# A change to a kernel

A Trainium2 kernel in raw Bass. Each change is traced through the code before it is run; then its result is given, and at the end why.

## The inputs

From the reference program:

~~~python
D_MODEL = 1024
BATCH = 1
SEQ = 512
DEPTH = 2
A_HEADS = 4
A_DK = 128
A_DV = 128
A_KD = A_HEADS * A_DK
A_WIDTH = A_HEADS * A_DV
A_CHUNK = 64
B_Q_HEADS = 8
B_KV_HEADS = 2
B_HEAD_DIM = 64
B_WIDTH = B_Q_HEADS * B_HEAD_DIM
B_KV_WIDTH = B_KV_HEADS * B_HEAD_DIM
WINDOW = 128
ROPE_DIM = B_HEAD_DIM // 4
ROPE_THETA = 500000.0
AB_IN_WIDTH = 2 * A_KD + 2 * A_WIDTH + B_WIDTH + 2 * B_KV_WIDTH
AB_OUT_WIDTH = A_WIDTH + B_WIDTH
POOL_WINDOWS = (2, 4, 8, 16)
POOL_GROUPS = 4
POOL_GROUP = D_MODEL // POOL_GROUPS
D_FF = 2816
CONV_WIDTH = 3
N_EVEN = (DEPTH + 1) // 2
N_ODD = DEPTH // 2
ALPHA = (2.0 * DEPTH) ** 0.25
BETA = (8.0 * DEPTH) ** -0.25
LN_EPS = 1e-5
RMS_EPS = 1e-6
F32 = jnp.float32
CTX_LEN = 256
GRID_W = 64
N_EVEN_2 = (DEPTH + 1) // 2
N_ODD_2 = DEPTH // 2
N_MOD = 6
EPS = 1e-6
MIX_WIDTH = D_MODEL
FOURIER_WIDTH = MIX_WIDTH // 2
FOURIER_GROUPS = 4
FOURIER_GROUP_DIM = FOURIER_WIDTH // FOURIER_GROUPS
GLA_HEADS = 4
GLA_DV = GLA_VAL_WIDTH // GLA_HEADS
def setup_inputs(seed=0):
    out = dict(first_inputs(seed))
    for name, value in second_inputs(seed + 1).items():
        if name != "x":
            out[name + "_2"] = value
    return out
def setup_inputs(seed=0):
    import zlib
    import numpy as np
    out = dict(_drawn_inputs(seed))
    spreads = {}
    factors = {'hgrn_norm_g': 8.0,
     'attn_sinks': 8.0,
     'pool_scale': 8.0,
     'ffn_conv_b': 8.0,
     'g_norm_mix_2': 3.739,
     'g_norm_ffn_2': 3.175,
     'g_norm_final_2': 2.723,
     'g_gla_out_2': 7.183,
     'g_q_2': 8.0,
     'g_k_2': 8.0,
     'b_ffn_conv_2': 3.739}
    for name, (base, spread) in spreads.items():
        noise = np.random.default_rng([zlib.crc32(name.encode()), seed]).standard_normal(out[name].shape)
        drawn = base * np.exp(spread * noise) if base else spread * noise
        out[name] = __import__('jax').numpy.asarray(drawn.astype(out[name].dtype))
    for name, factor in factors.items():
        out[name] = (out[name] * factor).astype(out[name].dtype)
    return out
~~~

## The kernel

This version passes the check below. Parts that the changes do not touch are left out, as marked.

~~~python
from contextlib import ExitStack, contextmanager
import numpy as np
import concourse.bass as bass
from concourse import mybir
F32 = mybir.dt.float32
F32R = mybir.dt.float32r
I32 = mybir.dt.int32
U8 = mybir.dt.uint8
ALU = mybir.AluOpType
ACT = mybir.ActivationFunctionType
AX = mybir.AxisListType
P = 128
D = 1024
KD = D // P
CTX, LAT = 256, 512
TALL = CTX + LAT
CHUNK = 128
# ... lines 18 to 20 left out
FG = FT // 2
NMOD = 6 * KD
JW = 192
# ... lines 24 to 26 left out
ROW_OF = {0: 0, 1: 0, 2: 1}
# ... lines 28 to 30 left out
LN_EPS, RMS_EPS, EPS = 1e-5, 1e-6, 1e-6
EPS_COL = {1e-5: "eps5", 1e-6: "eps6"}
NEG = -1.0e30
TWO_PI = 2.0 * np.pi
LATS = slice(CTX, TALL)
# ... lines 36 to 52 left out
    def wait(self, engine, *tickets):
        due = []
        for t in tickets:
            if t is None:
                continue
            value = t.value
            if t.loop is not None and t.loop.closed:
                value += (t.loop.count - 1) * t.loop.strides.get(t.counter.name, 0)
            inside = t.loop is not None and not t.loop.closed
            key = (engine, t.counter.name, inside)
            if self.waited.get(key, -1) >= value:
                continue
            self.waited[key] = value
            if inside:
                value = self.engines[engine].snap(value + t.loop.index * t.loop.strides.get(t.counter.name, 0))
            due.append((t.counter.sem, value))
        for sem, value in due:
            self.engines[engine].wait_ge(sem, value)
# ... lines 71 to 79 left out
    def pe(self, instruction):
        return self.done("pe", instruction)
    def act(self, instruction):
        return self.done("act", instruction)
    def dve(self, instruction):
        return self.done("dve", instruction)
# ... lines 86 to 94 left out
        made = {k: c.value - start[k] for k, c in self.counters.items() if c.value != start[k]}
# ... lines 96 to 99 left out
class Kernel:
    def __init__(self, nc, ctx, ins, out):
        self.nc, self.ins, self.out = nc, ins, out
        self.p = Program(nc, ctx)
        self.tile = 0
        self.loaded, self.low = [None, None], [None, None]
# ... lines 106 to 110 left out
        self.free_ps = [[], []]
        sb = lambda name, shape, dt=F32: ctx.enter_context(nc.sbuf_tensor(name, shape, dt))
# ... lines 113 to 123 left out
        self.mean = sb("mean", [P, LAT])
        self.rstd = sb("rstd", [P, TALL])
        self.coef = sb("coef", [P, 4, 2, KD])
        self.c_act = sb("c_act", [P, 3 * KD])
        self.rows = nc.dram_tensor("mod_rows", (4, 2, 6 * D), F32, kind="Internal").ap()
        self.modulations_done = []
        self.columns_read = None
        self.tmp = [sb(f"tmp{i}", [P, LAT]) for i in range(2)]
        self.ps = ctx.enter_context(nc.psum_tensor("ps", [P, 8, BANK], F32))
        self.x_done = self.h_done = self.coef_read = self.bank_free = self.mods_made = self.rstd_free = None
        self.h_plain = [None] * KD
        self.x_tile, self.tmp_free = [None] * KD, [[], []]
    def col(self, name, i=0, n=1):
        at = SMALL[name][0] + i
        return self.small[:, at:at + n]
# ... lines 139 to 145 left out
        self.loaded[s] = p.done(f"w{s}", nc.sync.dma_start(self.w_raw[s][:, 0:kt * P], at), 16)
    def split_tile(self, s, kt):
        p, nc = self.p, self.nc
        raw, hi, lo = (t[s][:, 0:kt * P] for t in (self.w_raw, self.w_hi, self.w_lo))
        p.wait("act", self.loaded[s], self.free_hl[s])
# ... lines 151 to 164 left out
    def load(self, dst, src, *after):
        p = self.p
        p.wait("sp", *after)
        return p.done("load", self.nc.sync.dma_start(dst, src), 16)
# ... lines 169 to 183 left out
    def run(name, n, kt=KD):
        return [(name, i, kt) for i in range(n)]
# ... lines 186 to 191 left out
class Stream:
    def __init__(self, k, name, first, count, hi, lo, tokens, ready=None):
        self.k, self.name, self.first, self.count, self.kt = k, name, first, count, ORDER[k.tile][2]
        self.hi, self.lo, self.tokens = hi, lo, tokens
        self.ready = list(k.h_ready[:self.kt]) if ready is None else ready
        self.kept = {}
# ... lines 198 to 205 left out
    def product(self, s, low, ps):
        k, p, nc = self.k, self.k.p, self.k.nc
        p.wait("pe", low, *k.free_ps[s])
        wh = k.w_hi[s][:, 0:self.kt * P].rearrange("p (k n) -> p k n", n=P)
        wl = k.w_lo[s][:, 0:self.kt * P].rearrange("p (k n) -> p k n", n=P)
        for c in range(self.kt):
            if self.ready:
                p.wait("pe", self.ready[c])
# ... lines 214 to 218 left out
        self.ready = ()
        product = p.pe(last)
# ... lines 221 to 224 left out
        ps = k.ps[:, 2 * s:2 * s + 2, :]
        product = self.product(s, k.low[s], ps)
# ... lines 227 to 245 left out
        self.made = product
    def take(self, n, s, consume):
        self.k.free_ps[s] = list(consume(n, s, self.k.ps[:, 2 * s:2 * s + 2, :], self.made))
    def run(self, consume, **strides):
        k, p = self.k, self.k.p
        s0, count = k.tile % 2, self.count
        total = {"pe": 2, "act": 2, "dve": 2, "w0": 16, "w1": 16}
        if self.jobs is not None:
            nv = len(self.jobs.vectors)
            for name, n in (("pe", 2), ("act", 2), ("dve", 2 * nv * (KD - POOL_TILES[nv] + 1)), ("m0", 16), ("m1", 16), ("r0", 16), ("r1", 16)):
                total[name] = total.get(name, 0) + n
            total["pool"] = 2 * nv * (2 * POOL_TILES[nv] - 1)
        for name, n in strides.items():
            total[name] = total.get(name, 0) + n
        def tiles(ns):
            for n in ns:
                self.step(n, s0 if n % 2 == 0 else 1 - s0, consume)
        peeled = 3
        passes = (count - 2 * peeled) // 2
        if self.jobs is not None:
            passes = min(passes, (self.jobs.count - peeled) // 2)
        if passes < 2:
            tiles(range(count))
        else:
            tiles(range(peeled))
            with p.repeat(passes, **total) as i:
                carry = lambda t: t and Ticket(t.counter, t.value, p.loop)
                k.free_hl = [carry(t) for t in k.free_hl]
                k.free_w = [carry(t) for t in k.free_w]
                k.free_ps = [[carry(t) for t in ts] for ts in k.free_ps]
                k.low = [carry(t) for t in k.low]
                k.loaded = [carry(t) for t in k.loaded]
                self.kept = {name: carry(t) for name, t in self.kept.items()}
                self.made = carry(self.made)
                if self.jobs is not None:
                    self.jobs.kept = {name: carry(t) for name, t in self.jobs.kept.items()}
                    self.jobs.made = carry(self.jobs.made)
                for u in range(2):
                    self.step(i * 2 + (peeled + u), 1 - s0 if u == 0 else s0, consume)
            k.tile += 2 * passes
            tiles(range(peeled + 2 * passes, count))
        self.take(count - 1, (s0 + count - 1) % 2, consume)
        if self.jobs is not None:
            for n in range(count, self.jobs.count + 2):
                slot = (s0 + n) % 2
                self.jobs.store(n - 2, slot)
                if self.hosted(n, 1):
                    self.jobs.reduce(1 - slot)
            k.modulations_done = self.jobs.read_all()
class Sums:
    def __init__(self, k, tokens, square):
        self.k, self.tokens, self.square, self.count = k, tokens, square, 0
    def add(self, f, written):
# ... lines 299 to 303 left out
        for t0, tn, bank in segments(self.tokens):
            value = k.x[:, f, t0:t0 + tn]
            i = k.next_tmp()
            if self.square:
                p.wait("act", written, *k.tmp_free[i])
# ... lines 309 to 319 left out
        sb = lambda n, shape: ctx.enter_context(k.nc.sbuf_tensor(f"{n}_{name}", shape, F32))
# ... lines 321 to 323 left out
        self.part, self.term = sb("m_part", [P, 2, JW]), sb("m_term", [P, 2, JW])
        self.row = [sb(f"m_row{s}", [1, 2, JW]) for s in range(2)]
class Modulations:
# ... lines 327 to 330 left out
        self.raw, self.part, self.term, self.made = space.raw, space.part, space.term, None
        self.acc, self.row = ([t[:, 0:nv, :] for t in ts] for ts in (space.acc, space.row))
        self.kept = {"stored0": k.p.at("r0"), "stored1": k.p.at("r1")}
        self.after = list(k.modulations_done)
    def fetch(self, j, s, *after):
        k, p = self.k, self.k.p
        first = (self.layer * JOBS) + self.first
        src = k.ins["ada_w" if self.block == 0 else "w_mod"]
# ... lines 339 to 348 left out
    def compute(self, j, s):
        k, p, nc = self.k, self.k.p, self.k.nc
        static = isinstance(j, int)
        ready = [self.kept[f"loaded{s}"], self.kept.get(f"reduced{s}"), k.c_done if static else None]
        c = lambda v, kk: k.c_act[:, v * KD + kk:v * KD + kk + 1]
        made = [None] * len(self.vectors)
        p.wait("pool", *ready, self.made)
        n_pool = POOL_TILES[len(self.vectors)]
        for kk in range(KD - n_pool, KD):
            for i, v in enumerate(self.vectors):
                w, part, term = self.raw[s][:, kk, :], self.part[:, i, :], self.term[:, i, :]
# ... lines 360 to 364 left out
            if kk > KD - n_pool:
                for i in range(len(self.vectors)):
                    part, term = self.part[:, i, :], self.term[:, i, :]
                    p.wait("pool", made[i])
                    made[i] = p.pool(nc.gpsimd.tensor_tensor(part, part, term, ALU.add))
        parts, made = made[-1], [None] * len(self.vectors)
        p.wait("dve", *ready)
# ... lines 372 to 379 left out
        p.wait("dve", parts, *made)
# ... lines 381 to 383 left out
        self.made = made[-1]
        if not static or j + 2 < self.count:
            self.fetch(j + 2, s, self.made)
    def reduce(self, s):
        k, p, nc = self.k, self.k.p, self.k.nc
        p.wait("pe", self.made, self.kept.get(f"taken{s}"), k.ones_set)
# ... lines 390 to 393 left out
    def store(self, j, s):
        k, p, nc = self.k, self.k.p, self.k.nc
        p.wait("act", self.kept[f"reduced{s}"], self.kept[f"stored{s}"])
# ... lines 397 to 400 left out
        rows = k.rows[self.block * 2 + self.layer, :, :].rearrange("v (j n) -> v j n", n=JW)[v0:v0 + len(self.vectors)]
        if isinstance(j, int):
            out = rows[:, self.first + j, :]
        else:
            out = rows[:, bass.ds(nc.sync.snap(j + self.first), 1), :].rearrange("v o n -> v (o n)")
        p.wait("sp", read)
        self.kept[f"stored{s}"] = p.done(
            f"r{s}", nc.sync.dma_start(out.unsqueeze(0), self.row[s][:, :, :]), 16)
        self.stores = [self.kept["stored0"], self.kept["stored1"]]
    def read_all(self):
        return [self.made, *self.stores]
class Stages(Kernel):
    def constants(self):
        p, nc, ins = self.p, self.nc, self.ins
# ... lines 415 to 420 stand in the diff
        p, nc = self.p, self.nc
        p.wait("act", self.consts)
        self.c_done = p.act(nc.scalar.activation(self.c_act[:, :], self.col("c1", 0, 3 * KD), ACT.Silu))
        with ExitStack() as ctx:
            jobs = Modulations(Space(self, ctx, "start"), 0, 0, 0, START_JOBS, [0])
            jobs.start(0)
            for n in range(jobs.count):
                jobs.compute(n, n % 2)
                jobs.reduce(n % 2)
# ... lines 430 to 435 stand in the diff
        mods = self.mods1 if block == 0 else self.mods2
        turn = self.rstd[0:NMOD, 0:2 * P].rearrange("f (v c) -> f v c", v=2)
        rows = self.rows[block * 2 + layer, :, :].rearrange("v (f c) -> v f c", c=P)
        for v in range(nv):
            p.wait("sp", *self.modulations_done, self.rstd_free)
            loaded = p.done("turn", nc.sync.dma_start(turn[0:n, v, :], rows[ROW_OF[vectors[v]], f0:f1, :]), 16)
        p.wait("pe", loaded, self.columns_read)
# ... lines 443 to 445 left out
        self.rstd_free = turned = p.pe(last)
        p.wait("dve", turned, self.consts)
# ... lines 448 to 472 left out
    def residual(self, block, layer, m, tokens, gate=None):
        x_ready = self.x_done
        def consume(n, s, ps, product):
            p, nc = self.p, self.nc
            p.wait("dve", product, x_ready if isinstance(n, int) else None)
            for t0, tn, bank in segments(tokens):
                g = self.mod(block, layer, m, n, seg=bank) if gate is None else gate(n)
                x = self.x[:, n if isinstance(n, int) else bass.ds(n, 1), t0:t0 + tn]
                if not isinstance(n, int):
                    x = x.rearrange("p o t -> p (o t)")
                done = p.dve(nc.vector.scalar_tensor_tensor(x, ps[:, bank, 0:tn], g, x, ALU.mult, ALU.add))
            self.x_done = done
            if self.sums is not None:
                self.due.append((n, done))
            return (done,)
        return consume
    def reciprocal_root(self, r, total, width, eps, made):
        p, nc = self.p, self.nc
        p.wait("act", made, self.rstd_free)
# ... lines 492 to 494 left out
    def coefficients(self, block, layer, m, which, seg):
# ... lines 496 to 499 left out
        p.wait("dve", self.mods_made, self.consts, self.coef_read)
# ... lines 501 to 504 left out
        made = p.dve(nc.vector.tensor_tensor(b, scale, self.col("ln_b", which * KD, KD), ALU.mult))
# ... lines 506 to 510 left out
    def modulated(self, f, t0, tn, xr, seg, made, plain=None):
# ... lines 512 to 515 left out
        p.wait("dve", made, *(self.tmp_free[i] if plain is None else ()))
# ... lines 517 to 523 left out
    def layer_norm(self, which, layer=None, m=None, plain=None):
        p, nc = self.p, self.nc
        t0, tn = CTX, LAT
        mean, r = self.mean[:, :], self.rstd[:, t0:t0 + tn]
        ready = self.coefficients(0, layer, m, which, 1) if m is not None else None
        self.add_sums()
        p.wait("act", self.sums.done)
        made = self.bank_free = p.act(nc.scalar.activation(mean, self.ps[:, 6, 0:tn], ACT.Copy, scale=1.0 / D))
# ... lines 532 to 537 left out
        rstd = self.reciprocal_root(r, self.ps[:, 6, 0:tn], D, LN_EPS, self.sums.done)
        self.sums = None
        p.wait("dve", rstd, ready)
        if m is not None:
            p.wait("pool", ready)
# ... lines 543 to 554 left out
        self.rstd_free = xr
# ... lines 556 to 561 left out
        ready = p.dve(nc.vector.tensor_copy(b, self.mods1[:, 0, 0:KD]))
# ... lines 563 to 568 left out
    def rms_modulate(self, layer, m, gain, tokens):
        p, nc = self.p, self.nc
        for _, _, bank in segments(tokens):
# ... lines 572 to 574 left out
        for t0, tn, bank in segments(tokens):
# ... lines 576 to 578 left out
        for f in range(KD):
            for t0, tn, bank in segments(tokens):
# ... lines 581 to 583 left out
                p.wait("dve", roots[bank], ready, *self.tmp_free[i])
# ... lines 585 to 590 left out
        self.rstd_free = self.coef_read = self.h_done
    def ffn(self, block, layer, tokens, sums, hosting=None):
        p, nc = self.p, self.nc
        with ExitStack() as ctx:
# ... lines 595 to 604 left out
            for half in range(2):
# ... lines 606 to 615 left out
                def convolve(j, part, ps, product, kept):
                    out = conv[part]
                    shifts = ((2, 0), (1, 1), (0, 2)) if block == 0 else ((1, 0), (0, 1), (-1, 2))
                    p.wait("act", product, kept)
# ... lines 620 to 624 left out
                    for d, tap in shifts:
# ... lines 626 to 628 left out
                        for t0, tn, bank in segments(tokens):
                            lo, hi = max(d, 0), tn + min(d, 0)
                            o = out[:, t0 + lo:t0 + hi]
                            last = p.dve(nc.vector.scalar_tensor_tensor(o, ps[:, bank, lo - d:hi - d], taps(j, part, tap),
# ... lines 633 to 635 left out
                def consume(n, s, ps, product):
                    if isinstance(n, int):
                        is_u, j = n % 2 == 0, n // 2
                    else:
                        is_u, j = s == consume.s0, consume.pair
                    if is_u:
                        made = convolve(j, 0, ps, product, up.kept.get("silu"))
                        p.wait("act", made, up.kept.get("gated"))
                        up.kept["silu"] = p.act(nc.scalar.activation(act[:, tall], conv[0][:, tall], ACT.Silu))
                        return (made,)
                    where = j if isinstance(j, int) else bass.ds(j, 1)
                    hi, lo = g_hi[:, where, :], g_lo[:, where, :]
                    if not isinstance(j, int):
                        hi, lo = hi.rearrange("p o t -> p (o t)"), lo.rearrange("p o t -> p (o t)")
                    if block == 1:
                        made = convolve(j, 1, ps, product, up.kept.get("gated"))
                        p.wait("dve", made, up.kept["silu"], up.kept.get("low"))
                        gated = p.dve(nc.vector.tensor_tensor(g[:, tall], act[:, tall], conv[1][:, tall], ALU.mult))
                        read = made
                    else:
                        p.wait("dve", product, up.kept["silu"], up.kept.get("low"))
                        read = gated = p.dve(nc.vector.tensor_tensor(g[:, tall], act[:, tall], ps[:, 1, 0:LAT], ALU.mult))
                    up.kept["gated"] = gated
                    p.wait("act", gated, down_done)
                    high = p.act(nc.scalar.activation(hi, g[:, tall], ACT.Copy))
                    p.wait("dve", high)
                    low = up.kept["low"] = p.dve(nc.vector.tensor_tensor(lo, g[:, tall], hi.bitcast(F32), ALU.subtract))
                    self.g_ready = [*self.g_ready[1:], low]
                    return (read,)
# ... lines 665 to 669 left out
                ready = [self.g_ready[0]] * (FG - 1) + [self.g_ready[1]]
# ... lines 671 to 686 left out
        up.run(consume, act=conv + 2, dve=2 * conv + 2)
    def keep(self, dst, tokens, scale=1.0, func=ACT.Copy):
        t_first = TALL - tokens
        def consume(n, s, ps, product):
            p, nc = self.p, self.nc
            p.wait("act", product, self.z_free if isinstance(n, int) else None)
            for t0, tn, bank in segments(tokens):
                at = dst[:, n if isinstance(n, int) else bass.ds(n, 1), t0 - t_first:t0 - t_first + tn]
                if not isinstance(n, int):
                    at = at.rearrange("p o t -> p (o t)")
                self.z_done = p.act(nc.scalar.activation(at, ps[:, bank, 0:tn], func, scale=scale))
            return (self.z_done,)
        return consume
    def straight(self, name, first, count, tokens, consume, **strides):
        Stream(self, name, first, count, self.h_hi, self.h_lo, tokens).run(consume, **strides)
    def decayed_products(self, steps, att, masks, q, k, combs, diagonal, units, made, zeroed, scale=1.0):
        p, nc = self.p, self.nc
        W = combs[0].shape[1]
        reads = [None, None]
        def prepare(i):
            b, level, backward, mask = steps[i]
# ... lines 708 to 712 left out
            shape = [P, W // (2 * half), half]
# ... lines 714 to 717 left out
            ready = p.dve(nc.vector.tensor_tensor(cc[:, :, right], bb[:, :, right], mid, ALU.subtract))
            p.wait("act", ready)
            decays = p.act(nc.scalar.activation(comb, comb, ACT.Exp, scale=scale))
            p.wait("dve", decays)
            for side, factor in ((left, qq), (right, kk)) if backward else ((left, kk), (right, qq)):
                ready = p.dve(nc.vector.tensor_tensor(cc[:, :, side], cc[:, :, side], factor[:, :, side], ALU.mult))
            return comb, comb, mask, ready
        now = (*diagonal, made)
        for i in range(len(steps) + 1):
# ... lines 727 to 729 left out
            lhs, rhs, mask, ready = now
# ... lines 731 to 733 left out
    def load_masks(self, masks, name, att, after):
# ... lines 735 to 737 left out
        loaded = self.load(wide, self.ins[name], after)
        p.wait("pool", loaded)
# ... lines 740 to 742 left out
    def products_to(self, att, lhs, rhs, units, made, mask):
        p, nc = self.p, self.nc
        last = None
        for b0 in range(0, len(units), 8):
# ... lines 747 to 755 left out
            got = self.ps[:, 4 + 2 * pair:6 + 2 * pair, :].rearrange("p b (i t) -> p (b i) t", t=P)[:, 0:n, :]
            self.att_free[pair] = self.att_done = p.dve(nc.vector.copy_predicated(
                att[:, b0:b0 + n, :], mask.unsqueeze(1).to_broadcast([P, n, P]), got))
        return last
    def even_mixer1(self):
        p, nc, ins = self.p, self.nc, self.ins
        self.z_free = None
        NC = LAT // CHUNK
        with ExitStack() as ctx:
            sb = lambda name, shape, dt=F32: ctx.enter_context(nc.sbuf_tensor(name, shape, dt))
            z = sb("z1", [P, 22, LAT])
            v = sb("v1", [P, NC, 5 * P])
# ... lines 768 to 774 stand in the diff
                self.transposes(v[:, :, f * P:(f + 1) * P], z[:, 17 + f, :], units, self.z_done)
            self.z_done = self.evicted
            zk = z[:, 16:17, :]
            z_done = self.z_done
            self.hgrn(ins, z, v, z_done)
            self.window_attention(ins, z, zk, v, z_done)
            self.sums = Sums(self, LAT, False)
            self.straight("out1", 0, KD, LAT, self.residual(0, 0, 2, LAT), dve=2)
    def hgrn(self, ins, z, v, z_done):
        p, nc = self.p, self.nc
        H, NC = 4, LAT // CHUNK
        W = H * LAT
        with ExitStack() as ctx:
            sb = lambda name, shape, dt=F32: ctx.enter_context(nc.sbuf_tensor(name, shape, dt))
            flat = lambda a, i: a[:, i:i + H, :].rearrange("p h t -> p (h t)")
            q, f, gate = flat(z, 0), flat(z, 4), flat(z, 8)
            k = sb("hk", [P, W])
            b = sb("hb", [P, W])
            comb = sb("hcomb", [P, W])
            att = sb("hatt", [P, H * NC, P])
            kd_t = flat(z, 18).rearrange("p (n c) -> p n c", c=P)
            state = f.rearrange("p (h c v) -> p h c v", h=H, c=NC)
# ... lines 797 to 803 stand in the diff
            made = p.dve(nc.vector.tensor_tensor(e, self.col("lb_raw", 0, H), self.col("lb_raw", 0, H), ALU.subtract))
            p.wait("act", made, z_done)
            made = p.act(nc.scalar.activation(e, e, ACT.Exp))
            p.wait("dve", made)
            made = p.dve(nc.vector.reciprocal(raw, e))
            p.wait("dve", made)
# ... lines 810 to 833 left out
            p.wait("dve", logs, loaded)
# ... lines 835 to 861 left out
            for c in range(NC - 1):
# ... lines 863 to 865 left out
                got = p.pe(last)
                p.wait("dve", got, zero)
# ... lines 868 to 904 left out
    def transposes(self, dst, src, units, made):
        p, nc = self.p, self.nc
        for b0 in range(0, len(units), 8):
# ... lines 908 to 911 left out
            for i, (rows, cols) in enumerate(group):
                last = nc.tensor.matmul(self.ps[:, 4 + 2 * pair + i // 4, (i % 4) * P:(i % 4) * P + rows_n], src[rows, cols],
                                        self.ident[rows, rows], is_transpose=True, start=True, stop=True)
            last = p.pe(last)
            p.wait("act", last)
            n = len(group)
            got = self.ps[:, 4 + 2 * pair:6 + 2 * pair, :].rearrange("p b (i t) -> p (b i) t", t=P)[:, 0:n, 0:rows_n]
            self.att_free[pair] = self.evicted = p.act(nc.scalar.activation(dst[:, b0:b0 + n, 0:rows_n], got, ACT.Copy))
        return last
    def window_attention(self, ins, z, zk, v, z_done):
        p, nc = self.p, self.nc
# ... lines 923 to 995 stand in the diff
                made = p.dve(nc.vector.tensor_reduce(m[:, :], sn, AX.X, ALU.max))
                p.wait("dve", made)
                made = p.dve(nc.vector.tensor_tensor(m[:, :], m[:, :], self.col("sinks", 0, NQ), ALU.max))
                p.wait("dve", made)
                p.dve(nc.vector.tensor_tensor(es[:, :], self.col("sinks", 0, NQ), m[:, :], ALU.subtract))
                made = p.dve(nc.vector.tensor_tensor(sn, sn, m[:, :].unsqueeze(2).to_broadcast([P, NQ, nk]), ALU.subtract))
                p.wait("act", made)
                p.act(nc.scalar.activation(es[:, :], es[:, :], ACT.Exp))
                made = p.act(nc.scalar.activation(sn, sn, ACT.Exp))
                p.wait("dve", made)
                made = p.dve(nc.vector.tensor_reduce(rs[:, :], sn, AX.X, ALU.add))
                p.wait("dve", made)
                made = p.dve(nc.vector.tensor_tensor(rs[:, :], rs[:, :], es[:, :], ALU.add))
# ... lines 1009 to 1038 stand in the diff
    def pool_mixer(self, layer, which):
        p, nc, ins = self.p, self.nc, self.ins
        with ExitStack() as ctx:
            sb = lambda name, shape, dt=F32: ctx.enter_context(nc.sbuf_tensor(name, shape, dt))
            h, recip = sb("pool_h", [P, KD, LAT]), sb("pool_recip", [P, 4, LAT])
            gate, wins = sb("pool_gate", [P, KD]), [sb(f"pool_win{i}", [P, LAT]) for i in range(4)]
            loaded = self.load(recip[:, :, :], ins["recip"], self.x_done)
# ... lines 1046 to 1049 left out
            p.wait("dve", loaded, gated)
            self.sums = Sums(self, LAT, False)
            for f in range(KD):
                p.wait("dve", self.h_plain[f])
                src = h[:, f, :]
                made = wins_free[f % 2]
                for d in range(f // 2 + 1):
                    w = 1 << d
                    dst = wins[d % 2 + 2 * (f % 2)][:, :]
# ... lines 1059 to 1061 left out
                    src = dst
# ... lines 1063 to 1073 left out
    def even_mixer2(self):
        p, nc, ins = self.p, self.nc, self.ins
        T = TALL
# ... lines 1077 to 1094 left out
    def fourier(self, ctx, more, z_done):
        p, nc, ins = self.p, self.nc, self.ins
        sb = lambda name, shape, dt=F32: ctx.enter_context(nc.sbuf_tensor(name, shape, dt))
# ... lines 1098 to 1103 left out
        loaded = self.load(con[:, :, :, :], ins["dft_ctx"])
        done = None
        for g in range(4):
            p.wait("pe", loaded, z_done, done, self.att_free[0], self.att_free[1])
# ... lines 1108 to 1110 left out
            got = p.pe(last)
            p.wait("act", got, done)
            rows = p.act(nc.scalar.activation(a, self.ps[:, 4:7, :].rearrange("p b (i c) -> p (b i) c", c=2 * P), ACT.Copy))
            p.wait("pe", rows)
# ... lines 1115 to 1122 left out
            got = p.pe(last)
            p.wait("act", got, done)
# ... lines 1125 to 1127 left out
        self.h_done = done
        self.att_free = [done, done]
    def gla(self, z, v):
        p, nc, ins = self.p, self.nc, self.ins
        T, H, NC = TALL, 4, TALL // CHUNK
        W = 2 * T
        with ExitStack() as ctx:
# ... lines 1135 to 1142 left out
            reset = sb("greset", [P, T])
# ... lines 1144 to 1148 left out
            loaded, zeroed = self.load_masks(masks, "masks2", att, start)
# ... lines 1150 to 1152 left out
            for d in range(2):
                loga, b0 = logas[d], 4 - 4 * d
                p.wait("pe", loaded, self.h_done, *self.free_ps[0], *self.free_ps[1])
# ... lines 1156 to 1159 left out
                got = p.pe(last)
                p.wait("act", got)
# ... lines 1162 to 1179 left out
            for d in range(2):
# ... lines 1181 to 1183 left out
                p.wait("dve", made, loaded)
# ... lines 1185 to 1187 left out
                if d == 1:
                    p.wait("dve", free)
# ... lines 1190 to 1192 left out
                    p.wait("dve", free)
# ... lines 1194 to 1207 left out
            p.wait("dve", kept)
# ... lines 1209 to 1219 left out
            p.wait("act", kept)
# ... lines 1221 to 1238 left out
            for n in range(NC - 1):
                for d in range(2):
# ... lines 1241 to 1248 left out
                    p.wait("dve", got, stepped[d])
# ... lines 1250 to 1255 left out
            for h in range(H):
# ... lines 1257 to 1268 left out
                p.wait("act", got, read, free_o[h % 2])
# ... lines 1270 to 1272 left out
                for t0, tn, bank in segments(T):
                    i = self.next_tmp()
                    p.wait("act", *self.tmp_free[i])
# ... lines 1276 to 1280 left out
                p.wait("act", summed, self.rstd_free)
# ... lines 1282 to 1293 left out
    def attention(self):
        p, nc, ins = self.p, self.nc, self.ins
        T, NH, NKV, NT = TALL, 8, 2, LAT // P
        NS = T // P
        with ExitStack() as ctx:
# ... lines 1299 to 1324 left out
            for i in range(len(parts) + 1):
                if i < len(parts):
# ... lines 1327 to 1329 left out
                    p.wait("act", z_done, *self.tmp_free[tmp_i])
# ... lines 1331 to 1352 left out
            def rotate(i, b):
                nonlocal roped
                x = parts[i][0]
                p.wait("pe", normed[i], loaded, rotated[b], free_o[b])
                got = p.pe(nc.tensor.matmul(self.ps[:, 6 + b, :], rot[:, :], x, start=True, stop=True))
                p.wait("dve", got, loaded, roped)
# ... lines 1359 to 1371 left out
            def scores(h, t):
                sl, bank = h % 2, 2 * (t % 2)
                p.wait("pe", keys, queries[h], free_bank[t % 2], *self.free_ps[t % 2])
                for i in range(2):
                    last = nc.tensor.matmul(self.ps[:, bank + i, 0:T // 2], q[:, h, t * P:(t + 1) * P],
                                            k[:, h // 4, i * (T // 2):(i + 1) * (T // 2)], start=True, stop=True)
                scored = p.pe(last)
                got = self.ps[:, bank:bank + 2, 0:T // 2]
                sc = s[:, sl, t, :]
                at = slice(sl * NT + t, sl * NT + t + 1)
                p.wait("dve", scored, free_s[sl])
                made = p.dve(nc.vector.tensor_reduce(nm[:, at], got, AX.XY, ALU.max))
                p.wait("dve", made)
                made = p.dve(nc.vector.tensor_scalar(nm[:, at], nm[:, at], -(P ** -0.5), None, ALU.mult))
                p.wait("act", made)
                made = free_bank[t % 2] = p.act(nc.scalar.activation(sc.rearrange("p (i k) -> p i k", i=2), got, ACT.Exp,
                                                scale=P ** -0.5, bias=nm[:, at], accum_out=rs[:, at]))
                p.wait("dve", made)
                made = p.dve(nc.vector.reciprocal(rs[:, at], rs[:, at]))
                p.wait("dve", made)
                probs[sl] = p.dve(nc.vector.tensor_scalar(sc, sc, rs[:, at], None, ALU.mult))
# ... lines 1393 to 1429 left out
        rstd = self.reciprocal_root(self.rstd[:, LATS], self.ps[:, 6, 0:LAT], D, EPS, self.sums.done)
# ... lines 1431 to 1511 left out
        cn, sn = dft(n)
# ... lines 1513 to 1515 left out
    r, col = np.meshgrid(np.arange(LAT // 64), np.arange(64), indexing="ij")
    ang = np.concatenate([r.reshape(-1, 1).astype(np.float32) * inv, col.reshape(-1, 1).astype(np.float32) * inv], -1)
# ... lines 1518 to 1525 left out
    rows, cols = w.shape
# ... lines 1527 to 1536 left out
    parts = {
        "c1": columns(g["c"][0]), "c2": columns(g["c_2"][0]), "cc2": columns(g["c_ctx_2"]),
        "ada_b": columns(g["ada_b"]), "mod_b": columns(g["b_mod_2"]), "ln_g": columns(g["ln_g"]), "ln_b": columns(g["ln_b"]),
        "lb_raw": columns(g["hgrn_lb_raw"]), "norm_g": columns(g["hgrn_norm_g"]), "pool_scale": columns(g["pool_scale"]),
        "fcw": columns(g["ffn_conv_w"]), "fcb": columns(g["ffn_conv_b"]), "gmix": columns(g["g_norm_mix_2"]),
        "gffn": columns(g["g_norm_ffn_2"]), "gfin": columns(g["g_norm_final_2"]), "bgate": columns(g["b_gla_gate_2"]),
# ... lines 1543 to 1574 left out
    ins = {n: nc.dram_tensor(f"in_{n}", v.shape, mybir.dt.from_np(v.dtype), kind="ExternalInput").ap()
           for n, v in arrays.items()}
# ... lines 1577 to 1580 left out
~~~

## The check

Each version is built for the chip and then run in the instruction-level simulator with its race detector on. The run must end, and the outputs must be finite and agree with the reference within bounds. A version can fail by a data race, a semaphore race, a deadlock, NaN or inf, wrong values, a read of memory that it has not written, or a refusal by the build. The simulator fills memory that was never written with NaN and refuses most reads of bytes that still belong to an earlier tile.

## Change 1, to the kernel above

~~~diff
--- before.py
+++ after.py
@@ -415,6 +415,7 @@
         self.load(self.small[:, :], ins["small"])
         self.load(self.ident[:, :], ins["ident"])
         self.load(self.x[:, :, LATS], ins["x"])
+        self.load(self.mean[:, :].bitcast(I32), ins["positions"].to_broadcast([P, LAT]))
         self.consts = self.load(self.x[:, :, 0:CTX], ins["ctx"])
         self.ones_set = p.pool(nc.gpsimd.memset(self.ones[:, :], 1.0))
     def condition_start(self):
@@ -430,6 +431,29 @@
                 jobs.store(n, n % 2)
             self.modulations_done = jobs.read_all()
         self.columns_of(0, 0, [0], 0, 2 * KD)
+    def rotary_table(self, i):
+        p, nc = self.p, self.nc
+        ang, turns, dst, quarter = self.mean[:, :], self.rstd[:, 0:LAT], self.tmp[i][:, :], (0.0, 0.25)[i]
+        if i == 0:
+            p.wait("dve", self.consts)
+            made = p.dve(nc.vector.tensor_copy(ang, ang.bitcast(I32)))
+            p.wait("dve", made)
+            self.angles = p.dve(nc.vector.tensor_scalar(ang, ang, self.col("inv_freq"), None, ALU.mult))
+        p.wait("dve", self.angles, self.rstd_free, *self.tmp_free[i])
+        made = p.dve(nc.vector.tensor_scalar(turns, ang, float(1.0 / TWO_PI), quarter, ALU.mult, ALU.add))
+        p.wait("dve", made)
+        made = p.dve(nc.vector.tensor_scalar(turns, turns, 12582912.0, -12582912.0, ALU.add, ALU.add))
+        src = ang
+        for part in (6.28125, 0.0019350051879882812, 3.0199159819e-07):
+            p.wait("dve", made)
+            made = self.rstd_free = p.dve(nc.vector.scalar_tensor_tensor(dst, turns, -part, src, ALU.mult, ALU.add))
+            src = dst
+        p.wait("dve", made)
+        made = p.dve(nc.vector.tensor_scalar(dst, dst, quarter * TWO_PI, 3.1415925, ALU.add, ALU.min))
+        p.wait("dve", made)
+        self.angles_read = p.dve(nc.vector.tensor_scalar(dst, dst, -3.1415925, None, ALU.max))
+        p.wait("act", self.angles_read)
+        self.tables = p.act(nc.scalar.activation(dst, dst, ACT.Sin))
     def columns_of(self, block, layer, vectors, f0, f1):
         p, nc = self.p, self.nc
         n, nv = f1 - f0, len(vectors)
@@ -768,7 +792,13 @@
             with ExitStack() as inner:
                 st = Stream(self, "in1", 0, 22, self.h_hi, self.h_lo, LAT)
                 st.host(Modulations(Space(self, inner, "in1"), 0, 0, START_JOBS, JOBS - START_JOBS, [0]))
-                st.run(self.keep(z, LAT), act=2)
+                keep = self.keep(z, LAT)
+                def consume(n, s, ps, product):
+                    kept = keep(n, s, ps, product)
+                    if isinstance(n, int) and n in (19, 20):
+                        self.rotary_table(n - 19)
+                    return kept
+                st.run(consume, act=2)
                 self.columns_of(0, 0, [0], 2 * KD, NMOD)
             for f in range(5):
                 units = [(slice(0, P), slice(t * P, (t + 1) * P)) for t in range(NC)]
@@ -797,7 +827,7 @@
             reset = self.mean
             masks = sb("hmasks", [P, LEVELS + 1, P], U8)
             lb = sb("hlb", [P, 4 * H])
-            loaded = self.load(reset[:, :], ins["reset1"])
+            loaded = self.load(reset[:, :], ins["reset1"], self.angles_read)
             loaded, zeroed = self.load_masks(masks, "masks1", att, None)
             raw, e, prob, one_less = (lb[:, i * H:(i + 1) * H] for i in range(4))
             p.wait("dve", self.consts)
@@ -923,73 +953,52 @@
         NB, QT, NQ = LAT // P, 4, 8
         with ExitStack() as ctx:
             sb = lambda name, shape, dt=F32: ctx.enter_context(nc.sbuf_tensor(name, shape, dt))
-            pos_i = sb("pos_i", [P, LAT], I32)
-            ang, turns = sb("ang", [P, LAT]), sb("turns", [P, LAT])
-            sin, cos = sb("sin1", [P, LAT]), sb("cos1", [P, LAT])
+            turned = sb("turned1", [P, LAT])
+            sin, cos = self.tmp[0][:, :], self.tmp[1][:, :]
             rot = sb("rot1", [P, 3, P])
             kk = sb("kk1", [P, 2, LAT])
             mask = sb("wmask", [P, 2 * P])
-            s = sb("scores1", [P, NQ, 2 * P])
-            pt = sb("probs1t", [P, 2 * NQ, P])
+            s = [sb("scores1", [P, NQ, 2 * P]), z[:, 0:4, :].rearrange("p h (i k) -> p (h i) k", k=2 * P)]
+            pt = [sb("probs1t", [P, 2 * NQ, P]), z[:, 4:8, :].rearrange("p h (i k) -> p (h i) k", k=P)]
             m, rs, es = sb("wm", [P, NQ]), sb("wrs", [P, NQ]), sb("wes", [P, NQ])
             o = z[:, 8:12, :]
             self.load(rot[:, :, :], ins["rot1"], self.h_done)
-            self.load(mask[:, :], ins["wmask"])
-            loaded = self.load(pos_i[:, :], ins["positions"].to_broadcast([P, LAT]))
-            p.wait("dve", loaded, self.h_done)
-            made = p.dve(nc.vector.tensor_copy(ang[:, :], pos_i[:, :]))
-            p.wait("dve", made)
-            angles = p.dve(nc.vector.tensor_scalar(ang[:, :], ang[:, :], self.col("inv_freq"), None, ALU.mult))
-            parts = [6.28125, 0.0019350051879882812, 3.0199159819e-07]
-            for dst, quarter in ((sin, 0.0), (cos, 0.25)):
-                p.wait("dve", angles)
-                made = p.dve(nc.vector.tensor_scalar(turns[:, :], ang[:, :], float(1.0 / TWO_PI), quarter, ALU.mult, ALU.add))
-                p.wait("dve", made)
-                made = p.dve(nc.vector.tensor_scalar(turns[:, :], turns[:, :], 12582912.0, -12582912.0, ALU.add, ALU.add))
-                src = ang
-                for part in parts:
-                    p.wait("dve", made)
-                    made = p.dve(nc.vector.scalar_tensor_tensor(dst[:, :], turns[:, :], -part, src[:, :], ALU.mult, ALU.add))
-                    src = dst
-                p.wait("dve", made)
-                made = p.dve(nc.vector.tensor_scalar(dst[:, :], dst[:, :], quarter * TWO_PI, 3.1415925, ALU.add, ALU.min))
-                p.wait("dve", made)
-                angles = made = p.dve(nc.vector.tensor_scalar(dst[:, :], dst[:, :], -3.1415925, None, ALU.max))
-                p.wait("act", made)
-                tables = p.act(nc.scalar.activation(dst[:, :], dst[:, :], ACT.Sin))
+            loaded = self.load(mask[:, :], ins["wmask"])
             rotated, roped = [], None
             for j in range(QT + 1):
                 x = z[:, 12 + j, :] if j < QT else zk[:, 0, :]
                 bank = 4 + j % 2
                 p.wait("pe", loaded, z_done, rotated[j - 2] if j > 1 else self.h_done)
                 got = p.pe(nc.tensor.matmul(self.ps[:, bank, :], rot[:, 0, :], x, start=True, stop=True))
-                p.wait("dve", got, tables, roped)
-                made = p.dve(nc.vector.tensor_tensor(turns[:, :], self.ps[:, bank, :], sin[:, :], ALU.mult))
+                p.wait("dve", got, self.tables, roped)
+                made = p.dve(nc.vector.tensor_tensor(turned[:, :], self.ps[:, bank, :], sin, ALU.mult))
                 rotated.append(made)
-                made2 = p.dve(nc.vector.tensor_tensor(x, x, cos[:, :], ALU.mult))
+                made2 = p.dve(nc.vector.tensor_tensor(x, x, cos, ALU.mult))
                 p.wait("dve", made2, made)
-                roped = p.dve(nc.vector.tensor_tensor(x, x, turns[:, :], ALU.add))
+                roped = p.dve(nc.vector.tensor_tensor(x, x, turned[:, :], ALU.add))
+            self.tmp_free = [[roped], [roped]]
             for g in range(2):
                 p.wait("pe", roped, *rotated)
                 got = p.pe(nc.tensor.matmul(self.ps[:, 4 + g, :], rot[:, 1 + g, :], zk[:, 0, :], start=True, stop=True))
                 p.wait("act", got)
                 keys = p.act(nc.scalar.activation(kk[:, g, :], self.ps[:, 4 + g, :], ACT.Copy))
-            free = keys
             order = HEAD_ORDER
-            for n in range(NB):
-                k0 = max(n - 1, 0) * P
-                nk = (n + 1) * P - k0
+            banks = [self.ps[:, 4:8, :], self.ps[:, 0:4, :]]
+            free = [(keys,), (keys, *self.free_ps[0], *self.free_ps[1])]
+            free_s, free_pt = [self.h_done, self.h_done], [self.h_done, self.h_done]
+            def scores(n):
+                ps, sn = banks[n % 2], s[n % 2][:, :, 0:min(n + 1, 2) * P]
+                k0, nk = max(n - 1, 0) * P, sn.shape[2]
                 m0 = 2 * P - nk
-                p.wait("pe", roped, free)
+                p.wait("pe", roped, *free[n % 2])
                 for i, h in enumerate(order):
                     rows = slice((h % 2) * 64, (h % 2) * 64 + 64)
-                    last = nc.tensor.matmul(self.ps[:, 4 + i // 2, (i % 2) * 256:(i % 2) * 256 + nk],
+                    last = nc.tensor.matmul(ps[:, i // 2, (i % 2) * 256:(i % 2) * 256 + nk],
                                             z[rows, 12 + h // 2, n * P:(n + 1) * P], kk[rows, h // 4, k0:k0 + nk],
                                             start=True, stop=True)
                 scored = p.pe(last)
-                got = self.ps[:, 4:8, :].rearrange("p b (i k) -> p (b i) k", k=256)[:, :, 0:nk]
-                sn = s[:, :, 0:nk]
-                p.wait("dve", scored, free)
+                got = ps.rearrange("p b (i k) -> p (b i) k", k=256)[:, :, 0:nk]
+                p.wait("dve", scored, free_s[n % 2])
                 made = p.dve(nc.vector.scalar_tensor_tensor(sn, got, 64 ** -0.5,
                              mask[:, m0:2 * P].unsqueeze(1).to_broadcast([P, NQ, nk]), ALU.mult, ALU.add))
                 p.wait("dve", made)
@@ -1009,30 +1018,39 @@
                 p.wait("dve", made)
                 made = p.dve(nc.vector.reciprocal(rs[:, :], rs[:, :]))
                 p.wait("dve", made)
-                probs = p.dve(nc.vector.tensor_tensor(sn, sn, rs[:, :].unsqueeze(2).to_broadcast([P, NQ, nk]), ALU.mult))
-                nkb = nk // P
-                p.wait("pe", probs)
+                return p.dve(nc.vector.tensor_tensor(sn, sn, rs[:, :].unsqueeze(2).to_broadcast([P, NQ, nk]), ALU.mult))
+            probs = scores(0)
+            for n in range(NB):
+                ready = probs
+                if n + 1 < NB:
+                    probs = scores(n + 1)
+                ps, sn, pn = banks[n % 2], s[n % 2], pt[n % 2]
+                nkb = min(n + 1, 2)
+                p.wait("pe", ready)
                 for i in range(NQ):
                     for j in range(nkb):
                         u = i * nkb + j
-                        last = nc.tensor.matmul(self.ps[:, 4 + u // 4, (u % 4) * P:(u % 4 + 1) * P], sn[:, i, j * P:(j + 1) * P],
+                        last = nc.tensor.matmul(ps[:, u // 4, (u % 4) * P:(u % 4 + 1) * P], sn[:, i, j * P:(j + 1) * P],
                                                 self.ident[:, :], is_transpose=True, start=True, stop=True)
-                turned = p.pe(last)
+                free_s[n % 2] = p.pe(last)
                 nu = NQ * nkb
-                p.wait("act", turned)
-                moved = p.act(nc.scalar.activation(pt[:, 0:nu, :],
-                              self.ps[:, 4:4 + nu // 4, :].rearrange("p b (i t) -> p (b i) t", t=P), ACT.Copy))
+                p.wait("act", free_s[n % 2], free_pt[n % 2])
+                moved = p.act(nc.scalar.activation(pn[:, 0:nu, :], ps[:, 0:nu // 4, :].rearrange("p b (i t) -> p (b i) t", t=P),
+                                                   ACT.Copy))
                 p.wait("pe", moved)
                 for i, h in enumerate(order):
                     rows = slice((h % 2) * 64, (h % 2) * 64 + 64)
                     for j in range(nkb):
-                        last = nc.tensor.matmul(self.ps[rows, 4, (h // 2) * P:(h // 2 + 1) * P],
-                                                v[:, k0 // P + j, (h // 4) * 64:(h // 4) * 64 + 64], pt[:, i * nkb + j, :],
+                        last = nc.tensor.matmul(ps[rows, 0, (h // 2) * P:(h // 2 + 1) * P],
+                                                v[:, max(n - 1, 0) + j, (h // 4) * 64:(h // 4) * 64 + 64], pn[:, i * nkb + j, :],
                                                 start=j == 0, stop=j == nkb - 1)
-                mixed = p.pe(last)
+                mixed = free_pt[n % 2] = p.pe(last)
                 p.wait("act", mixed)
-                free = p.act(nc.scalar.activation(o[:, :, n * P:(n + 1) * P],
-                                                  self.ps[:, 4, :].rearrange("p (i t) -> p i t", t=P), ACT.Copy))
+                mixed_out = p.act(nc.scalar.activation(o[:, :, n * P:(n + 1) * P], ps[:, 0, :].rearrange("p (i t) -> p i t", t=P),
+                                                       ACT.Copy))
+                free[n % 2] = (mixed_out,)
+            self.free_ps = [[mixed_out], [mixed_out]]
+            free = mixed_out
             for f in range(QT):
                 self.h_done = self.split(4 + f, CTX, LAT, o[:, f, :], free)
             self.att_free = [self.h_done, self.h_done]
~~~

### Trace

1. Hunks in order.
 - `constants`: a DMA of int32 positions into `self.mean`, on counter "load".
 - `rotary_table`: new. It uses `mean` as angles, `rstd[:, 0:LAT]` as turns and `tmp[i]` as destination, with DVE and ACT instructions.
 - `even_mixer1`: the consume of "in1" also calls `rotary_table(0)` and `(1)` at tiles 19 and 20.
 - `hgrn`: the load of `reset` (which is `self.mean`) now waits on `self.angles_read`.
 - `window_attention` setup: five [P, LAT] buffers go and `turned1` comes. `s` and `pt` become pairs whose second halves are `z[:, 0:4]` and `z[:, 4:8]`.
 - `window_attention` loop: two PSUM groups, banks 4–7 and 0–3; `scores(n + 1)` is issued before the rest of n; `free_ps` and `tmp_free` are reset.

2. Positions load. It stands before `self.consts = self.load(...ctx)`, so that ticket is five loads, 80 counts, and the full 80 needs the positions too. Could a later "load" DMA fill the count first? SP's next printed user of that counter is the `reset` load, held by `angles_read`, which comes after DVE's own `p.wait("dve", self.consts)`. The source and the broadcast are those of the removed line. Destination bytes match: 512 × 4 per partition. The first writer of `mean` elsewhere among printed lines is the `reset` load or `layer_norm`; lines 556–568 are partly out, and the visible copy there touches `b` and `mods1`.

3. Is tile 19 ever inside the loop? For "in1", count is 22, peeled is 3, and passes is (22 − 6)//2 = 8, unless the jobs lower it. The loop covers steps 3 to 18, then static `range(19, 22)`. `take(count - 1, ...)` after the tiles indicates that step n consumes n − 1, so consume(19) and consume(20) come in steps 20 and 21 with plain ints. Fewer passes would only lengthen the static tail. In the loop `n` is not an int, so `act=2` and the DVE stride stay exact. `kept` is returned unchanged, so `free_ps` and `z_done` are keep's own tickets.

4. `rotary_table(0)` by hand. DVE waits consts, copies `ang.bitcast(I32)` to `ang` in place (same address, same width, full overlap), waits, and multiplies by `inv_freq`. Then it waits `self.angles, self.rstd_free, *self.tmp_free[0]`. `rstd_free` is the PE transpose of the earlier `columns_of`, so turns overwrites nothing still being read. Each later DVE step waits on the one before, which the Trainium skill's VectorE page requires: the DRAIN does not make a same-engine read-after-write safe. `rstd_free` ends on the third subtraction, the last reader of turns. ACT takes Sin in place after `angles_read`.

5. `rotary_table(1)`. It waits `rstd_free` from call 0, so turns may be rewritten; `ang` is intact, since only `dst` was written after the multiply. `columns_of(0, 0, [0], 2 * KD, NMOD)` then makes SP wait `rstd_free` from call 1 before its DMA into `rstd`. The second `angles_read` follows the last read of `ang`, so the `reset` DMA into `mean` is ordered.

6. Do the tables survive in `tmp` until `window_attention`? `rotary_table` does not update `tmp_free`, and any `next_tmp` user in between would overwrite them. `transposes` as printed writes PSUM and `dst` only. Much of `hgrn` (810–833, 835–861, 868–904) and part of `columns_of` are left out, so this cannot be settled; no printed line of `hgrn` names `tmp`. An unseen line is not a finding.

7. Removed waits: `p.wait("dve", loaded, self.h_done)` is gone. Who orders DVE's read of `mask`? `loaded` is now the mask ticket, counting the rot load as well. PE waits it before the first rotation, and DVE waits `got` and later `scored`, so the edge passes through PE. `turned1` may lie on bytes from `hgrn`'s freed buffers. DVE writes it only after `got` of j=0, whose matmul waited `self.h_done`. `kk` is written by ACT after PE after `roped`.

8. Rotation. DVE waits `self.tables`, the second Sin; the cumulative ACT count covers the first. `turned` is rewritten at j+1 only after `roped` of j. `tmp_free = [[roped], [roped]]` names the last instruction, which waited on both table readers, `made2` and `made`. Later users of `tmp` are ordered.

9. New views. `z[:, 0:4]` becomes [P, 8, 256] and `z[:, 4:8]` becomes [P, 16, 128], both 2048 fp32 and contiguous per partition. They held `hgrn`'s q and f/state. Queries sit at 12–15, the key at 16, `o` at 8–11: disjoint. Their new writes wait `self.h_done`, directly in `free_s` and `free_pt` and through PE. `v` is a separate buffer.

10. Loop, n=0. `scores(0)` waits `keys` and writes banks 4–7, nk 128. `scores(1)` waits `keys` and both `free_ps` lists, then writes banks 0–3, nk 256, with s[1]. PE waits `ready` (probs 0), which follows DVE's read of banks 4–7, then transposes 8 units into banks 4–5. ACT moves 2 banks to pt[0]. The mix writes bank 4 after `moved`. `free[0] = (mixed_out,)`.

11. n=1: `scores(2)` waits `free[0]` on PE and `free_s[0]` (transposes of 0) on DVE. Sixteen units fill banks 0–3, and pt[1] takes them. n=3, last: no further scores; banks 0–3 again, with `free_pt[1]` from n=1. `max(n - 1, 0) + j` gives v chunks 2 and 3, equal to the former `k0 // P + j`. The `mask` slice uses the same `m0`.

12. `m`, `rs` and `es` stay single while two score sets overlap. Could `scores(n + 1)` overwrite one in use? All their users lie inside `scores`. The last is the probs multiply reading `rs`. The next set's first DVE instruction is followed by a wait on its count in the same cumulative "dve" counter, so probs n is complete before `m`, `es` or `rs` is rewritten. Nothing after `scores` reads them.

13. PSUM collisions. The two groups lie in different banks; within a group each hand-over has a wait. Accumulation is per head with `start=j == 0`, each group finished before the next starts in its bank. Were banks 0–3 free of `hgrn`? PE has waited `h_done` before any of this. At the end `free_ps` holds the n=3 `mixed_out`, the last access of banks 0–3, so "out1" is ordered.

14. Deadlock and space. Every new ticket was issued earlier in program order, the SP wait on `angles_read` included, so no cycle forms. Space falls by four [P, LAT] buffers. Operands are fp32 in SBUF, or one PSUM input for DVE.

15. Weighing: no printed line gives a fault. The riskiest new access is the `tmp` tables held across `hgrn`, unclosed because lines are left out. Next is `scores(n + 1)` into banks 0–3, closed by `p.wait("pe", roped, *free[n % 2])` with `free_ps` in it. The forecast is a pass, with a remainder for unseen users of `tmp`.

Verdict before the run: it passes the check (chance of passing: 84 in 100).

### Result

The version passed the check.

## Why change 1 passed

A near version failed with a semaphore race:

~~~text
SemaphoreRace: Activation (I-56) waits for semaphore $108 done_load >= 64, which can be met by SP (I-49) (incremented it to 16), SP (I-50) (incremented it to 32), SP (I-51) (incremented it to 48), SP (I-52) (incremented it to 64) and also by SP (I-50) (incremented it to 32), SP (I-51) (incremented it to 48), SP (I-52) (incremented it to 64), SP (I-53) (incremented it to 80): on hardware the wait may pass after either.
~~~

From that version to this one:

~~~diff
--- before.py
+++ after.py
@@ -416,6 +416,6 @@
         self.load(self.ident[:, :], ins["ident"])
         self.load(self.x[:, :, LATS], ins["x"])
+        self.load(self.mean[:, :].bitcast(I32), ins["positions"].to_broadcast([P, LAT]))
         self.consts = self.load(self.x[:, :, 0:CTX], ins["ctx"])
-        self.positions = self.load(self.mean[:, :].bitcast(I32), ins["positions"].to_broadcast([P, LAT]))
         self.ones_set = p.pool(nc.gpsimd.memset(self.ones[:, :], 1.0))
     def condition_start(self):
@@ -436,5 +436,5 @@
         ang, turns, dst, quarter = self.mean[:, :], self.rstd[:, 0:LAT], self.tmp[i][:, :], (0.0, 0.25)[i]
         if i == 0:
-            p.wait("dve", self.positions)
+            p.wait("dve", self.consts)
             made = p.dve(nc.vector.tensor_copy(ang, ang.bitcast(I32)))
             p.wait("dve", made)
~~~

The weak place is the counter that `load` shares. `p.done("load", ...)` puts every load's 16 on one semaphore, and the rule that decides, from the message and the Trainium skill's DMA page, is that DMAs in flight together on one semaphore can fill each other's share of a count. Here the positions load stands before `self.consts = self.load(self.x[:, :, 0:CTX], ins["ctx"])`, so `consts` is the fifth load and stands for 80. Only all five loads can make 80, and `p.wait("dve", self.consts)` covers the positions too.

In the near version `consts` stood for 64 and `self.positions` was a fifth load, issued behind it with no wait. The message shows an Activation wait for `done_load >= 64`, likely `p.wait("act", self.consts)` in `condition_start`. SP I-49 to I-52 can meet it, and so can I-50 to I-53, leaving I-49 unfinished. I-49 is likely the `small` load, the first of the five and the source of `self.col("c1", 0, 3 * KD)`.

The next printed load that reuses the counter, `reset`, waits on `self.angles_read`, which follows the `consts` wait. Before the change the positions load did not follow the `ctx` load unordered: it stood in `window_attention`, behind the load that waits on `self.h_done`.

The trace in hindsight. The forecast was right. Step 2 decided it: five loads, 80 counts, and the question whether a later "load" DMA could fill the count first. It checked the DVE wait only; the near version broke at an Activation wait, which the same count of 80 covers. Two wordings are too wide: step 5's "only `dst` was written" passes over `turns`, which lies in `rstd` and leaves `ang` intact all the same, and step 14's "Operands are fp32" passes over the int32 source of the first copy. Recounted: 8 passes, unless the jobs lower them, cover steps 3 to 18; 8 units at n=0 fill banks 4 and 5; n=3 reads v chunks 2 and 3; five [P, LAT] buffers go and one comes.

Step 3 rested on the left-out body of `step`, and steps 2 and 6 on left-out users of `mean` and `tmp`. The pass settles for the simulator that nothing overwrites the tables across `hgrn`. It settles nothing about the chip.

To carry over. When a change adds a DMA to a counter shared by several loads, check that no load is issued unordered behind the ticket that other engines wait on. Either the ticket belongs to the last load of the batch, or the extra load first waits for something that follows those waits or all the increments that they count.
